# A change to a kernel

A Trainium2 kernel in Tile. Each change is traced through the code before it is run; then its result is given, and at the end why.

## The inputs

From the reference program:

~~~python
D_MODEL = 1024
BATCH = 1
SEQ = 1024
DEPTH = 2
HEAD_DIM = 64
A_WIDTH = D_MODEL // 2
A_HEADS = A_WIDTH // HEAD_DIM
CHUNK = 128
B_WIDTH = D_MODEL // 2
CONV_WIDTH = 31
IN_WIDTH = 2 * A_WIDTH + 2 * B_WIDTH
ATTN_HEADS = D_MODEL // HEAD_DIM
DILATED_PATTERNS = ((128, 1), (512, 4), (2048, 16))
BLOCK = 128
ROPE_THETA = 10000.0
D_FF = 2816
FFN_CONV_WIDTH = 3
EPS = 1e-6
NEG = -1e30
kernel_name = 'hybrid_gmlp_conformer_dilated_attn_block'
_drawn_inputs = setup_inputs
def setup_inputs(seed: int = 0) -> dict:
    key = jax.random.key(seed)
    keys = iter(jax.random.split(key, 32))
    n_even = (DEPTH + 1) // 2
    n_odd = DEPTH // 2
    f32 = jnp.float32
    def nrm(shape, scale):
        return jax.random.normal(next(keys), shape, f32) * scale
    def gain(shape):
        return 1.0 + nrm(shape, 0.02)
    return {
        'x': nrm((BATCH, SEQ, D_MODEL), 1.0),
        'even_norm_g': gain((n_even, D_MODEL)),
        'even_w_in': nrm((n_even, D_MODEL, IN_WIDTH), D_MODEL ** -0.5),
        'even_b_in': nrm((n_even, IN_WIDTH), 0.02),
        'even_v_ln_g': gain((n_even, A_WIDTH)),
        'even_v_ln_b': nrm((n_even, A_WIDTH), 0.02),
        'even_w_s': nrm((n_even, A_HEADS, CHUNK, CHUNK), CHUNK ** -0.5),
        'even_b_s': gain((n_even, A_HEADS, CHUNK)),
        'even_conv_w': nrm((n_even, CONV_WIDTH, B_WIDTH), CONV_WIDTH ** -0.5),
        'even_conv_b': nrm((n_even, B_WIDTH), 0.02),
        'even_conv_ln_g': gain((n_even, B_WIDTH)),
        'even_conv_ln_b': nrm((n_even, B_WIDTH), 0.02),
        'even_w_out': nrm((n_even, A_WIDTH + B_WIDTH, D_MODEL), (A_WIDTH + B_WIDTH) ** -0.5),
        'odd_norm_g': gain((n_odd, D_MODEL)),
        'odd_w_qkv': nrm((n_odd, D_MODEL, 3 * D_MODEL), D_MODEL ** -0.5),
        'odd_w_o': nrm((n_odd, D_MODEL, D_MODEL), D_MODEL ** -0.5),
        'ffn_norm_g': gain((DEPTH, D_MODEL)),
        'ffn_w_up': nrm((DEPTH, D_MODEL, 2 * D_FF), D_MODEL ** -0.5),
        'ffn_conv_w': nrm((DEPTH, FFN_CONV_WIDTH, 2 * D_FF), FFN_CONV_WIDTH ** -0.5),
        'ffn_conv_b': nrm((DEPTH, 2 * D_FF), 0.02),
        'ffn_w_down': nrm((DEPTH, D_FF, D_MODEL), D_FF ** -0.5),
        'final_norm_g': gain((D_MODEL,)),
    }
def setup_inputs(seed=0):
    import zlib
    import numpy as np
    out = dict(_drawn_inputs(seed))
    spreads = {}
    factors = {'even_norm_g': 3.247,
     'even_b_in': 3.333,
     'even_v_ln_g': 8.0,
     'even_v_ln_b': 8.0,
     'even_b_s': 6.438,
     'even_conv_b': 3.103,
     'even_conv_ln_g': 5.223,
     'even_conv_ln_b': 6.072,
     'odd_norm_g': 8.0,
     'ffn_norm_g': 3.229,
     'ffn_conv_b': 3.214,
     'final_norm_g': 2.74}
    for name, (base, spread) in spreads.items():
        noise = np.random.default_rng([zlib.crc32(name.encode()), seed]).standard_normal(out[name].shape)
        drawn = base * np.exp(spread * noise) if base else spread * noise
        out[name] = jnp.asarray(drawn.astype(out[name].dtype))
    for name, factor in factors.items():
        out[name] = (out[name] * factor).astype(out[name].dtype)
    return out
~~~

## The kernel

This version passes the check below. Parts that the changes do not touch are left out, as marked.

~~~python
from collections import deque
from contextlib import ExitStack
import numpy as np
import concourse.bass as bass
import concourse.tile as tile
from concourse import mybir
from concourse.masks import make_identity
from concourse._compat import with_exitstack
F32 = mybir.dt.float32
F32R = mybir.dt.float32r
AF = mybir.ActivationFunctionType
ALU = mybir.AluOpType
P = 128
D = 1024
S = 1024
NT = S // P
KT = D // P
HALF = 512
DEPTH = 2
AW = 512
# ... lines 21 to 34 stand in the diff
V_LAG = 11
MIX_LAG = 8
# ... lines 37 to 43 stand in the diff
D_TAIL = 4
LEADS = (4, 6)
START_AT = 8
class Ticker:
    def __init__(self):
        self.t = 0
        self.due = {}
        self.hooks = []
    def after(self, n, fn, late=0):
        self.due.setdefault(self.t + n, []).append((late, len(self.due), fn))
    def tick(self, n=1):
        for _ in range(n):
            self.t += 1
            for _, _, fn in sorted(self.due.pop(self.t, []), key=lambda e: e[0]):
                fn()
            for h in self.hooks:
                h()
    def until(self, cond):
        guard = 0
        while not cond():
            self.tick()
            guard += 1
            assert guard < 10000
    def drain(self):
        while self.due:
            self.tick()
class Meter:
    def __init__(self, eng, fixed, per_elem):
        self.eng, self.fixed, self.per_elem = eng, fixed, per_elem
        self.backlog = 0.0
    def __getattr__(self, name):
        fn = getattr(self.eng, name)
        def call(*args, **kw):
            dst = kw["out"] if "out" in kw else args[name == "bn_stats"]
            n = 1
            for d in dst.shape[1:]:
                n *= d
            self.backlog += self.fixed + self.per_elem * n
            return fn(*args, **kw)
        return call
    def step(self, us):
        self.backlog = max(0.0, self.backlog - us)
@with_exitstack
def block_kernel(ctx, tc, io, out):
    nc = tc.nc
    ctx.enter_context(tc.manual_schedule())
    tk = Ticker()
    vec = Meter(nc.vector, 0.12, 1.06e-3)
    pool = Meter(nc.gpsimd, 0.12, 2.25e-3)
    tk.hooks.append(lambda: (vec.step(1.28), pool.step(1.3)))
    after, tick = tk.after, tk.tick
    cpool = ctx.enter_context(tc.tile_pool(name="cpool", bufs=1))
    smpool = ctx.enter_context(tc.tile_pool(name="smpool", bufs=6))
    hpool = ctx.enter_context(tc.tile_pool(name="hpool", bufs=H_TILES))
    spool = ctx.enter_context(tc.tile_pool(name="spool", bufs=S_TILES))
    pspool = ctx.enter_context(
        tc.tile_pool(name="pspool", bufs=8, space=bass.MemoryType.PSUM))
    dpool = ctx.enter_context(
        tc.tile_pool(name="dpool", bufs=1, space=bass.MemoryType.DRAM))
    uid = [0]
    def nm(base):
        uid[0] += 1
        return f"{base}_{uid[0]}"
    def stile(shape=(P, D), dt=F32, name="s"):
        return spool.tile(list(shape), dt, tag="s", name=nm(name))
    def bank(name="ps"):
        return pspool.tile([P, HALF], F32, tag="ps", name=nm(name))
    def htile(shape=(P, 2, D), dt=F32R, name="h"):
        return hpool.tile(list(shape), dt, tag="h", name=nm(name))
    def hpair(shape, name):
        t = htile([P, 2, int(np.prod(shape[1:]))], name=name)
        if len(shape) == 2:
            return t[:, 0, :], t[:, 1, :]
        a, b = shape[1:]
        return tuple(t[:, z, :].rearrange("p (a b) -> p a b", a=a, b=b) for z in range(2))
    ident = cpool.tile([P, P], F32, tag="ident", name="ident")
    make_identity(nc, ident)
    mhalf = cpool.tile([P, 4], F32, tag="mhalf", name="mhalf")
    nc.gpsimd.memset(mhalf, -0.5)
    def param(key, shape, l=None):
        t = cpool.tile(list(shape), F32, tag=key, name=nm(key))
        nc.sync.dma_start(t, io[key] if l is None else io[key][l])
# ... lines 126 to 131 left out
        (eng or vec).tensor_tensor(lo, src, f32v(hi), op=ALU.subtract)
# ... lines 133 to 135 left out
    class Weights:
        def __init__(self, groups):
# ... lines 138 to 141 left out
            self.raws = deque()
            self.parts = deque()
            self.lo_eng = None
        def fetch(self):
            if self.nf < len(self.items):
# ... lines 147 to 149 left out
                self.raws.append(raw)
        def split_next(self, now=False):
# ... lines 152 to 155 left out
            raw = self.raws.popleft()
# ... lines 157 to 165 left out
            self.parts.append((hi, lo))
        def take(self, spread, delay=0):
            n = self.sizes[self.gi]
            self.gi += 1
            while len(self.parts) < n:
                self.split_next(True)
            ws = [self.parts.popleft() for _ in range(n)]
            if self.gi < len(self.sizes):
                left = self.sizes[self.gi] - len(self.parts)
                for i in range(left):
# ... lines 176 to 185 left out
    def inv_sqrt_newton(sm, v, y0, t, y):
# ... lines 187 to 192 left out
        vec.tensor_scalar(sm[:, t], sm[:, t], -0.5, 1.5, op0=ALU.mult, op1=ALU.add)
# ... lines 194 to 203 left out
    class Normed:
# ... lines 205 to 217 left out
        def wait(self, t):
            tk.until(lambda: self.done[t] == 4)
            return self.at(t)
        def wait_tile(self, i):
            tk.until(lambda: self.done[i // 4] > i % 4)
            return self.at(i // 4)
    def rms_start(x_t):
# ... lines 225 to 227 left out
        def mean():
            vec.tensor_scalar(sm[:, 1:2], sm[:, 0:1], 1.0 / D, EPS,
                              op0=ALU.mult, op1=ALU.add)
# ... lines 231 to 234 left out
    def rms_scale(xn, sm, x_t, gb, on_pool):
        if on_pool:
            nc.scalar.activation(xn, x_t, AF.Copy, scale=sm[:, 4:5])
# ... lines 238 to 241 left out
    def norm_tile(i, x_t, gb, hT, on_pool, start=False):
# ... lines 243 to 249 left out
        def d():
            st["ps"] = []
            for b in range(2):
# ... lines 253 to 256 left out
                st["ps"].append(ps)
        def e():
            c0 = (i % 4) * P
            src = st["ps"]
            if hT.raw is not None:
                hT.raw[i] = r = stile([P, 2, HALF], name="xr")
                for b, ps in enumerate(src):
                    nc.scalar.copy(r[:, b, :], ps)
                src = [r[:, b, :] for b in range(2)]
            for b, ps in enumerate(src):
                hh, hl = hT.block(i // 4, b)
                v = ps.rearrange("p (k t) -> p k t", k=4)
                split(v, hh[:, :, c0:c0 + P], hl[:, :, c0:c0 + P])
            hT.done[i // 4] += 1
        if start:
            after(1, a, 3)
            after(2, lambda: st["mean"](), 1)
            after(3, c)
            after(3, d)
            after(4, e, 2)
            return
        after(1, a)
        after(2, lambda: st["mean"]())
        after(3, c)
        after(4 + extra, d)
        after(5 + extra, e)
    def first_half(hT, ws, outs):
        for q in range(2):
            x = hT.wait_tile(2 * q + 1)
            cs = slice(q * 256, q * 256 + 256)
            for n, (wh, wl) in enumerate(ws):
                whv = wh.rearrange("p (k c) -> p k c", k=KT)
                wlv = wl.rearrange("p (k c) -> p k c", k=KT)
                if q == 0:
                    outs[(n, 0)] = bank("psu")
                for k in range(KT):
                    mm3(outs[(n, 0)][:, cs], (whv[:, k, :], wlv[:, k, :]),
                        x(k, cs), k == 0, k == KT - 1)
                    if k % 4 == 3:
                        yield
    def up_units(hT, ws, outs, done=None, early=False):
        if early:
            yield from first_half(hT, ws, outs)
            for n in range(len(ws)):
                after(1, lambda n=n: done(n, 0))
        for t in range(1 if early else 0, 2):
            x = hT.wait(t)
            for n, (wh, wl) in enumerate(ws):
                whv = wh.rearrange("p (k c) -> p k c", k=KT)
                wlv = wl.rearrange("p (k c) -> p k c", k=KT)
                ps = bank("psu")
                outs[(n, t)] = ps
                for k in range(KT):
                    mm3(ps, (whv[:, k, :], wlv[:, k, :]), x(k), k == 0, k == KT - 1)
                    if k == KT - 1 and done is not None:
                        after(1, lambda n=n, t=t: done(n, t))
                    if k % 2 == 1:
                        yield
    def drive(gen):
        for _ in gen:
            tick()
    def down_units(acts, ws, xs, then=None, to=None):
        to = to or xs
        n = len(ws)
        for i in range(NT):
            for t in range(2):
                sl = slice(t * HALF, (t + 1) * HALF)
                ps = bank("psd")
                for j in range(n):
                    ah, al = acts[j]
                    mm3(ps, (ah(i), al(i)), (ws[j][0][:, sl], ws[j][1][:, sl]),
                        j == 0, j == n - 1)
                    if j % 2 == 1 and j < n - 1:
                        yield
                after(1, lambda i=i, sl=sl, ps=ps: vec.tensor_tensor(
                    to[i][:, sl], ps, xs[i][:, sl], op=ALU.add))
                yield
            if then is not None:
                after(1, lambda i=i: then(i))
    def down_group(*args, **kw):
        drive(down_units(*args, **kw))
# ... lines 338 to 388 stand in the diff
            def done(n, t, c=c, outs=outs, st=st):
                if n != 1:
                    return
                sl = slice(t * HALF, (t + 1) * HALF)
                if t == 0:
                    st["sig"], st["h"] = stile(name="sig"), stile(name="h")
                nc.scalar.activation(st["sig"][:, sl], outs[(1, t)], AF.Sigmoid,
                                     bias=b_in[:, 12 + c:13 + c])
                vec.scalar_tensor_tensor(
                    st["h"][:, sl], outs[(0, t)], b_in[:, 8 + c:9 + c], st["sig"][:, sl],
                    op0=ALU.add, op1=ALU.mult)
                if t == 1:
                    queue_conv(c, st["h"])
            drive(up_units(hT, weights.take(3, 0 if c else W_DELAY), outs, done, c == 0))
        vgb = stile([P, 2, AW], name="vgb")
        vbi = stile([P, 2, AW], name="vbi")
        for r in range(2):
            nc.sync.dma_start(vgb[:, r, :], io["vln"][r:r + 1, :].partition_broadcast(P))
        nc.sync.dma_start(vbi[:, 0, :], io["b_v"][0:1, :].partition_broadcast(P))
        vhs = [(stile([P, NT, P], F32R, name="vh"), stile([P, NT, P], F32R, name="vl"))
               for _ in range(NC4)]
        v_done = [0]
        v_tmp = [None]
        def v_chain(i, ps):
            if i % 2 == 0:
                v_tmp[0] = stile([P, 2, AW], name="vn")
            sm = smpool.tile([P, 16], F32, tag="sm2", name=nm("sm2"), bufs=3)
            z = y = v_tmp[0][:, i % 2, :]
            def a():
                vec.tensor_tensor(z, ps, vbi[:, 0, :], op=ALU.add)
                nc.scalar.activation(z, z, AF.Gelu_apprx_tanh)
            def b():
                vec.bn_stats(sm[:, 0:6], z)
                vec.bn_aggr(sm[:, 6:8], sm[:, 0:6])
                vec.tensor_scalar_add(sm[:, 8:9], sm[:, 7:8], EPS)
                inv_sqrt_seed(sm, col(8), col(9))
            def c():
                inv_sqrt_newton(sm, col(8), col(9), col(10), col(11))
                vec.tensor_scalar(y, z, sm[:, 6:7], sm[:, 11:12],
                                        op0=ALU.subtract, op1=ALU.mult)
                pool.tensor_tensor(y, y, vgb[:, 0, :], op=ALU.mult)
                pool.tensor_tensor(y, y, vgb[:, 1, :], op=ALU.add)
            def d():
                for p4 in range(NC4):
                    hi_of(vhs[p4][0][:, i, :], y[:, p4 * P:(p4 + 1) * P])
                for p4 in range(NC4):
                    lo_of(vhs[p4][1][:, i, :], y[:, p4 * P:(p4 + 1) * P], vhs[p4][0][:, i, :])
                v_done[0] += 1
            after(1, a)
            after(2, b)
            after(4, c, -1)
            after(V_LAG, d)
# ... lines 441 to 447 stand in the diff
            ps = bank("psv")
            for k in range(KT):
                wh, wl = ws[k // 2]
                sl = slice((k % 2) * AW, (k % 2 + 1) * AW)
                mm3(ps, x(k, cs), (wh[:, sl], wl[:, sl]), k == 0, k == KT - 1)
                if k % 2 == 1:
# ... lines 454 to 460 stand in the diff
            out=wsT_r, in_=wsT_r, compare_op=ALU.is_ge, fill=0.0, base=0,
            pattern=[[0, A_HEADS], [1, P]], channel_multiplier=-1)
        wsh = stile([P, A_HEADS, P], F32R, name="wsh")
        wsl = stile([P, A_HEADS, P], F32R, name="wsl")
        after(4, lambda: split(wsT_r, wsh, wsl))
        us = {}
        yas = {}
        def mix_pair(c):
            st = {}
            def a():
                vh, vl = vhs[c]
                st["ps"] = []
                for e in range(2):
                    hh = 2 * c + e
                    ps = bank("psm")
                    ch = slice(e * HD, (e + 1) * HD)
                    mm3(ps, (wsh[:, hh, :], wsl[:, hh, :]), (vh[:, :, ch], vl[:, :, ch]),
                        True, True)
                    st["ps"].append(ps)
            def b():
                st["mixed"] = mixed = stile([P, NT, P], name="mixed")
                for e in range(2):
                    hh = 2 * c + e
                    nc.scalar.activation(
                        mixed[:, :, e * HD:(e + 1) * HD],
                        st["ps"][e].rearrange("p (c d) -> p c d", d=HD),
                        AF.Identity, bias=bs[:, hh:hh + 1])
            def d():
                st["pt"] = []
                for t in range(2):
                    pt = bank("pst")
                    for i in range(4):
                        nc.tensor.transpose(pt[:, i * P:(i + 1) * P],
                                            st["mixed"][:, 4 * t + i, :], ident)
                    st["pt"].append(pt)
            def e():
                u = us[c]
                for t in range(2):
                    sl = slice(t * HALF, (t + 1) * HALF)
                    vec.tensor_tensor(u[:, sl], st["pt"][t], u[:, sl], op=ALU.mult)
                yh, yl = hpair([P, S], "ya")
                split(u, yh, yl)
                yas[c] = tok_view(yh, yl)
            after(MIX_LAG + 1, a)
            after(MIX_LAG + 2, b)
            after(MIX_LAG + 4, d)
            after(MIX_LAG + 5, e)
        for c in range(NC4):
            outs = {}
            def done(n, t, c=c, outs=outs):
                if t == 0:
                    us[c] = stile(name="u")
                sl = slice(t * HALF, (t + 1) * HALF)
                nc.scalar.activation(us[c][:, sl], outs[(0, t)], AF.Gelu_apprx_tanh,
                                     bias=b_in[:, c:c + 1])
                if t == 1:
                    mix_pair(c)
            drive(up_units(hT, weights.take(2), outs, done))
        weights.lo_eng = None
        ybs = {}
        def yb_chain(t):
            yns = [None] * 4
            sm = smpool.tile([P, 48], F32, tag="sm4", name=nm("sm4"), bufs=1)
            st = {"ps": []}
            def turn(q):
                i = 4 * t + q
                ps = bank("psc")
                for c in range(NC4):
                    nc.tensor.transpose(ps[:, c * P:(c + 1) * P],
                                        accs[c][:, i * P:(i + 1) * P], ident)
                st["ps"].append(ps)
            def stats(q):
                vec.bn_stats(sm[:, 6 * q:6 * q + 6], st["ps"][q])
                vec.bn_aggr(sm[:, 24 + 2 * q:26 + 2 * q], sm[:, 6 * q:6 * q + 6])
            def inv():
                var = sm[:, 24:32].rearrange("p (q e) -> p q e", e=2)[:, :, 1]
                vec.tensor_scalar_add(sm[:, 32:36], var, EPS)
                inv_sqrt_seed(sm, slice(32, 36), slice(36, 40))
            def root():
                inv_sqrt_newton(sm, slice(32, 36), slice(36, 40), slice(40, 44), slice(44, 48))
                mean = sm[:, 24:32].rearrange("p (q e) -> p q e", e=2)[:, :, 0]
                vec.scalar_tensor_tensor(sm[:, 32:36], mean, -1.0, sm[:, 44:48],
                                         op0=ALU.mult, op1=ALU.mult)
            def rows(q):
                if q % 2 == 0:
                    st["yn"] = stile([P, 2, AW], name="yn")
                yns[q] = yn = st["yn"][:, q % 2, :]
                nc.scalar.activation(yn, st["ps"][q], AF.Identity,
                                     bias=sm[:, 32 + q:33 + q], scale=sm[:, 44 + q:45 + q])
            def back(cp):
                yb = stile([P, 2, HALF], name="yb")
                pbs = []
                for e in range(2):
                    c = 2 * cp + e
                    pb = bank("psb")
                    for q in range(4):
                        nc.tensor.transpose(pb[:, q * P:(q + 1) * P],
                                            yns[q][:, c * P:(c + 1) * P], ident)
                    pbs.append(pb)
                def act():
                    for e in range(2):
                        c = 2 * cp + e
                        nc.scalar.activation(yb[:, e, :], pbs[e], AF.Silu,
                                             bias=clnb[:, c:c + 1], scale=clng[:, c:c + 1])
                def spl():
                    yh = stile([P, 2, HALF], F32R, name="ybh")
                    yl = stile([P, 2, HALF], F32R, name="ybl")
                    split(yb, yh, yl)
                    ybs[(t, cp)] = (yh, yl)
                after(1, act)
                after(2, spl)
            for q in range(4):
                after(1 + q // 2, lambda q=q: turn(q))
                after(2 + q // 2, lambda q=q: stats(q), 1)
            after(4, inv)
            after(5, root)
            for q in range(4):
                after(6 + q // 2, lambda q=q: rows(q))
# ... lines 579 to 585 stand in the diff
                started.append(tk.t)
                yb_chain(0)
                after(4, lambda: yb_chain(1))
        tk.hooks.append(yb_hook)
        xb = [htile([P, 2, D], F32, "x") for _ in range(2)]
        xs = [xb[i // 2][:, i % 2, :] for i in range(4)] + [stile(name="x") for _ in range(4)]
        for i in range(NT):
            nc.sync.dma_start(xs[i], x_src[i * P:(i + 1) * P, :])
        for ks in ((0, 1), (2, 3)):
            tk.until(lambda: all(k in yas for k in ks))
            down_group([yas[k] for k in ks], weights.take(4), xs)
        tk.until(lambda: len(ybs) == 4)
        tk.hooks.remove(background)
        tk.hooks.remove(yb_hook)
        def yb_view(c):
            def pick(part):
                return lambda i: ybs[(i // 4, c // 2)][part][
                    :, c % 2, (i % 4) * P:(i % 4 + 1) * P]
            return pick(0), pick(1)
        late()
        down_group([yb_view(k) for k in range(NC4)], weights.take(4), xs, then(xs))
    def act_dram(l):
        return dpool.tile([NPAIR, P, S], F32, tag=f"act{l}", name=f"act{l}")
    def ffn_up(l, acts):
        fcw = param("fcw", [P, 2 * NPAIR, 3], l)
        fcb = param("fcb", [P, 2 * NPAIR], l)
        raws = {}
        first = []
        def fetch(j):
            if j < NPAIR:
                raws[j] = (stile(name="wr"), stile(name="wr"))
                for n in range(2):
                    src = io["w_up"][l, j + n * NPAIR].rearrange("p k c -> p (k c)")
                    nc.sync.dma_start(raws[j][n], src)
        def base(y, c, m, sl):
            nc.scalar.activation(y[:, sl], c, AF.Identity, bias=fcb[:, m:m + 1],
                                 scale=fcw[:, m, 2:3])
        def taps(y, c, before, m, sl):
            for tap in (1, 0):
                s = 2 - tap
                w = fcw[:, m, tap:tap + 1]
                o = sl.start
                if before is not None:
                    vec.scalar_tensor_tensor(
                        y[:, o:o + s], before[:, HALF - s:], w, y[:, o:o + s],
                        op0=ALU.mult, op1=ALU.add)
                vec.scalar_tensor_tensor(
                    y[:, o + s:o + HALF], c[:, :HALF - s], w, y[:, o + s:o + HALF],
                    op0=ALU.mult, op1=ALU.add)
        halves = (slice(0, HALF), slice(HALF, S))
        class Conv:
            def __init__(self, j):
                self.j, self.y, self.c, self.n = j, {}, {}, 0
            def put(self, n, t, c):
                if n not in self.y:
                    self.y[n] = stile(name="y")
                m = self.j + n * NPAIR
                self.c[(n, t)] = c
                base(self.y[n], c, m, halves[t])
                taps(self.y[n], c, self.c.get((n, 0)) if t else None, m, halves[t])
                self.n += 1
                if n == 0 and t == 1:
                    after(3, lambda: nc.scalar.activation(self.y[0], self.y[0], AF.Silu))
                if self.n == 4:
                    after(6, self.gate)
            def gate(self):
                vec.tensor_tensor(self.y[1], self.y[0], self.y[1], op=ALU.mult)
                after(1, lambda: nc.sync.dma_start(acts[self.j], self.y[1]))
        def view(part):
            return part.rearrange("p (k c) -> p k c", k=4)
        def start():
            fetch(0)
            def part():
                hi, lo = stile(dt=F32R, name="wh"), stile(dt=F32R, name="wl")
                raw = raws[0][len(first)]
                hi_of(hi, raw)
                after(1, lambda hi=hi, lo=lo, raw=raw: lo_of(lo, raw, hi))
                first.append((hi, lo))
            after(START_AT, part)
            after(START_AT + 2, part)
            after(START_AT + 4, lambda: fetch(1))
        def plain(hT):
            tk.until(lambda: len(first) == 2 and 1 in raws)
# ... lines 669 to 676 left out
        def plan(j, lead, lag=0):
# ... lines 678 to 685 left out
            def sums():
# ... lines 687 to 689 left out
                pool.tensor_tensor(s12[:, 0, :], v[:, 0, :], v[:, 1, :], op=ALU.add)
# ... lines 691 to 720 left out
        tails = deque()
# ... lines 722 to 736 left out
        class Pair:
            def __init__(self, j, hT):
                self.hT, self.o, self.cv, self.sn = hT, prep[j], Conv(j), {}
            def part(self, key, e):
                return self.o[key][0][:, e, :], self.o[key][1][:, e, :]
            def snap(self, key):
                self.sn[key] = stile([P, HALF], name="sn")
                nc.scalar.copy(self.sn[key], self.b)
            def p12(self, late=0):
# ... lines 746 to 749 left out
                def c11():
                    vec.tensor_tensor(self.a, self.a, self.sn["p1"], op=ALU.add)
# ... lines 752 to 756 left out
            def p57(self):
# ... lines 758 to 761 left out
                def c22():
                    self.e = bank("pse")
                    vec.tensor_tensor(self.e, self.c, self.sn["u3"], op=ALU.add)
                    self.sn["e"] = self.e
                after(2, c22)
            def p4(self):
                tk.until(lambda: "u3" in self.sn)
# ... lines 769 to 771 left out
            def p3(self):
                tk.until(lambda: "e" in self.sn and "s4" in self.o)
                hl = self.o["s4"]
                product(self.c, (hl[:, 0, :], hl[:, 1, :]), self.hT.block(1, 1), False, True)
                def c12():
                    vec.tensor_tensor(self.c, self.c, self.sn["u2"], op=ALU.add)
                    after(1, lambda: self.cv.put(0, 1, self.c))
                after(1, c12)
        def run(hT):
# ... lines 781 to 806 left out
            tails.extend((two.p4, two.p3))
            for j in range(3, NPAIR):
# ... lines 809 to 814 left out
                while tails:
                    tails.popleft()()
                p.p6()
                p.p57()
                tails.extend((p.p4, p.p3))
            return tails
        return start, run
    def ffn_down(l, acts, x_src, tails, then, late):
# ... lines 823 to 846 left out
        todo_f, todo_p = deque(steps), deque(steps)
        def ahead(n_f, n_p, done):
            while todo_f and len(steps) - len(todo_f) < done + n_f:
                fetch(*todo_f.popleft())
            while todo_p and len(steps) - len(todo_p) < done + n_p:
                part(*todo_p.popleft())
# ... lines 853 to 861 left out
        def finish(p, i, banks):
            t = 4 * p + i
            for h in range(2):
                sl = slice(h * HALF, (h + 1) * HALF)
                vec.tensor_tensor(xs[t][:, sl], banks[h], xs[t][:, sl], op=ALU.add)
# ... lines 867 to 870 left out
        while tails:
            tails.popleft()()
        done = 0
        for p in range(2):
# ... lines 875 to 882 left out
            for k, i in order:
                if k > seen:
# ... lines 885 to 892 left out
                    tk.until(lambda: (p, k) in w_op)
# ... lines 894 to 901 left out
    def attention(x_dram, hT, then, late):
        o_dram = dpool.tile([KT, P, S], F32, tag="o_dram", name="o_dram")
        l_dram = dpool.tile([KT, 16, P], F32, tag="l_dram", name="l_dram")
# ... lines 905 to 917 left out
        def lazy(name):
            box = []
            def get():
                if not box:
                    box.append(stile(name=name))
                return box[0]
            return get
        def rotate(raw, fin):
# ... lines 926 to 936 left out
            def add():
                vec.tensor_tensor(raw(), raw(), st["sw"], op=ALU.add)
# ... lines 939 to 947 left out
            after(8, add)
# ... lines 949 to 956 left out
        def prepare(hp):
            sets[hp] = {}
            def fin_k(kh, kl):
                k2 = [(hpair([P, S], "k") if e or hp % 2 else (stile(dt=F32R, name="k"), stile(dt=F32R, name="k")))
# ... lines 961 to 991 left out
        def scores(hp, e, qi, p):
# ... lines 993 to 1000 left out
            for a, w in ((0, min(n, cut)), (cut, n - cut)):
# ... lines 1002 to 1007 left out
                pss.append((a, w, ps))
            def top():
                for a, w, ps in pss:
                    vec.tensor_tensor_reduce(
                        out=p[:, a:a + w], in0=ps[:, :w],
                        in1=mask[:, S - n + a:S - n + a + w],
                        op0=ALU.add, op1=ALU.max, scale=1.0,
# ... lines 1015 to 1018 left out
            def ex():
                c = e * 8 + qi
                nc.scalar.activation(p, p, AF.Exp, bias=sm[:, 2:3], scale=0.125,
# ... lines 1022 to 1033 left out
        for (hp, e, j), gi in first.items():
            s_at.setdefault(gi - LEAD, []).append((hp, e, j, 0))
            s_at.setdefault(gi - LEAD + 1, []).append((hp, e, j, 1))
        ptiles = {}
        def do_scores(hp, e, j, odd):
            n0, n1 = P * (2 * j + 1), P * (2 * j + 2)
            if not odd:
                if n0 + n1 <= S:
# ... lines 1042 to 1070 left out
        def value(hp, e, j, g):
# ... lines 1072 to 1085 left out
            if j in (2, 1) and g == j:
# ... lines 1087 to 1089 left out
                def ev():
                    vec.tensor_tensor(o, po[HD:P, :], o, op=ALU.add)
# ... lines 1092 to 1124 left out
        def o_split(hp, o):
            oh, ol = hpair([P, S], "o")
# ... lines 1127 to 1137 left out
        def all_units():
# ... lines 1139 to 1148 left out
            for i in range(NT):
                xs.append(xb[i // 2][:, i % 2, :] if i < 4 else stile(name="x"))
                after(1, lambda i=i: nc.sync.dma_start(xs[i], x_dram[i * P:(i + 1) * P, :]))
            while any(k not in o_acts for k in O_GROUPS[0]):
# ... lines 1153 to 1157 left out
        def feed(n):
            state["want"] += n
            while state["done"] < state["want"] and not state["end"]:
# ... lines 1161 to 1165 left out
        while state["done"] < n_units * AHEAD:
            feed(1)
            tick()
        tk.until(lambda: "v" in sets[0])
# ... lines 1170 to 1175 left out
        for gi, step in enumerate(steps):
            hp = step[0]
            for a in s_at.get(gi, ()):
                tk.until(lambda: "q" in sets[a[0]])
# ... lines 1180 to 1195 left out
        while not state["end"]:
# ... lines 1197 to 1199 left out
        for n, ks in enumerate(O_GROUPS[1:]):
            tk.until(lambda: all(k in o_acts for k in ks))
            if ks is O_GROUPS[-1]:
                late()
            down_group([o_acts[k] for k in ks], weights.take(4), xs if n == 0 else xn,
                       then(xn) if ks is O_GROUPS[-1] else None, to=xn)
# ... lines 1206 to 1208 left out
    def mix_groups():
        w_in = [io["w_in"][m].rearrange("p k c -> p (k c)") for m in range(16)]
        g = [[w_in[8 + c], w_in[12 + c]] for c in range(NC4)]
        g += [[io["w_v"][k] for k in range(4)]]
        g += [[w_in[c]] for c in range(NC4)]
# ... lines 1214 to 1222 left out
    x_drams = {ph: dpool.tile([S, D], F32, tag=f"x_{ph}", name=f"x_{ph}")
# ... lines 1224 to 1233 left out
    def final(xs):
        gb = load_gain(4)
        def f(i):
# ... lines 1237 to 1243 left out
            def mean():
                vec.tensor_scalar(sm[:, 6:7], sm[:, 0:1], 1.0 / D, EPS,
                                  op0=ALU.mult, op1=ALU.add)
                vec.scalar_tensor_tensor(sm[:, 1:2], sm[:, 5:6], 1.0 / D, sm[:, 6:7],
                                         op0=ALU.mult, op1=ALU.add)
# ... lines 1249 to 1262 left out
    for i in range(NT):
        xt = stile(name="x0")
        nc.sync.dma_start(xt, io["x"][i * P:(i + 1) * P, :])
        xs.append(xt)
# ... lines 1267 to 1272 left out
    cw = param("cw", [P, NC4, CONV_W])
    cb = param("cb", [P, NC4])
    clng = param("clng", [P, NC4])
    clnb = param("clnb", [P, NC4])
# ... lines 1277 to 1282 left out
    tk.until(lambda: hT.done[0] >= 2 and len(weights.parts) == 2)
# ... lines 1284 to 1311 left out
    tk.drain()
def shape_constants():
    d = np.arange(P)[:, None] + (S - P) - np.arange(S)[None, :]
# ... lines 1315 to 1319 left out
    ang = np.arange(S, dtype=np.float32)[None, :] * inv[:, None]
# ... lines 1321 to 1325 left out
def layout(i):
# ... lines 1327 to 1335 left out
    a = {
# ... lines 1337 to 1346 left out
        "cw": i["even_conv_w"][0].reshape(CONV_W, NC4, P).transpose(2, 1, 0),
# ... lines 1348 to 1359 left out
def kernel(**inputs):
# ... lines 1361 to 1371 left out
    out = nc.dram_tensor("out_0_dram", (S, D), F32, kind="ExternalOutput").ap()
# ... lines 1373 to 1375 left out
    return r.results[0]["out_0_dram"].reshape(1, S, D)
~~~

## The check

Each version is built for the chip and then run in the instruction-level simulator with its race detector on. The run must end, and the outputs must be finite and agree with the reference within bounds. A version can fail by a data race, a semaphore race, a deadlock, NaN or inf, wrong values, a read of memory that it has not written, or a refusal by the build. The simulator fills memory that was never written with NaN and refuses most reads of bytes that still belong to an earlier tile. Tile gives a tile its slot at its first write; tiles of one tag take their slots in the order in which the code first writes them, while other ready work may be reordered; a deadlock over slots is found when the kernel is built. The race detector takes semaphore waits and drains, with what follows from them, as order. Queue order serves between TensorE's matmuls and transposes, except in the row-tile case below; on another engine it does not order a compute instruction's write after an earlier compute instruction's read, whatever the distance. It also counts as data races, when nothing orders them, two engines on one PSUM bank and 32-partition quadrant, reads included; two matmuls from different row tiles of one tiling mode into one bank and quadrant; and two Pool instructions in which different Q7 cores both read or both write the same 16 partitions, the cores being counted from each operand's start partition. A wait on an engine's compute instruction covers its earlier compute instructions. Most reads of SBUF or PSUM bytes last written under another tensor's name are refused, padding included.

## Change 1, to the kernel above

~~~diff
--- before.py
+++ after.py
@@ -21,14 +21,15 @@
 NC4 = AW // P
 A_HEADS = 8
 CONV_W = 31
-POOL_TAPS = (0, 10, 11, 19)
 HD = 64
 D_FF = 2816
 NPAIR = D_FF // P
 EPS = 1e-6
 NEG = -1e30
 O_GROUPS = ((0, 1, 2), (3, 4), (5, 6, 7))
-OWN_ACC = (2, 3)
+DMA_TAPS = (0, 13, 14, 15)
+DMA_PACE = 2
+DMA_STEPS = 6
 NORM_POOL = 6
 N_EXTRA = 4
 N_EXTRA2 = 2
@@ -37,7 +38,7 @@
 W_AT = 6
 W_DELAY = 6
 U_AHEAD = 16
-V_SLACK = [1.0, 0]
+V_SLACK = 1.0
 LAST_RATE = 0.6
 H_TILES = 14
 S_TILES = 23
@@ -338,51 +339,60 @@
     def tok_view(hi, lo):
         return (lambda i: hi[:, i * P:(i + 1) * P], lambda i: lo[:, i * P:(i + 1) * P])
     def mix(x_src, hT, then, late):
-        accs, pool_todo, conv_todo = [], deque(), deque()
-        counts = {}
-        slack = [1.1, 1.5]
+        accs, conv_todo = [], deque()
+        dma_todo, dma_last = {}, {}
+        left = [0]
+        slack = [1.1]
+        sides = dpool.tile([NC4, P, S], F32, tag="sides", name="sides")
         def queue_conv(c, h):
             acc = stile(name="acc")
             accs.append(acc)
             nc.scalar.activation(acc, h, AF.Identity, bias=cb[:, c:c + 1],
                                  scale=cw[:, c, CONV_W - 1:CONV_W])
-            n = POOL_TAPS[c]
-            counts[c] = n
-            own = c in OWN_ACC
-            side = []
-            def pool_tap(j):
+            taps = list(range(CONV_W - 2, -1, -1))
+            n = DMA_TAPS[c]
+            def dma_tap(j):
                 s = CONV_W - 1 - j
-                if own and not side:
-                    side.append(stile(name="side"))
-                    pool.memset(side[0][:, :s], 0.0)
-                    nc.scalar.activation(side[0][:, s:], h[:, :S - s], AF.Copy,
+                t = stile(name="tap")
+                start = len(dma_todo[c]) == n - 1
+                if start:
+                    pool.memset(t[:, :s], 0.0)
+                    nc.scalar.activation(t[:, s:], h[:, :S - s], AF.Copy,
                                          scale=cw[:, c, j:j + 1])
                 else:
-                    to = side[0] if own else acc
-                    t = stile(name="tap")
                     nc.scalar.activation(t, h, AF.Copy, scale=cw[:, c, j:j + 1])
-                    pool.tensor_tensor(to[:, s:], t[:, :S - s], to[:, s:], op=ALU.add)
-                counts[c] -= 1
+                def add():
+                    if start:
+                        nc.gpsimd.dma_start(sides[c], t)
+                    else:
+                        nc.gpsimd.dma_start(sides[c][:, s:], t[:, :S - s], accum_op=ALU.add)
+                    if not dma_todo[c]:
+                        after(1, close)
+                after(1, add)
+            def close():
+                t = stile(name="side")
+                nc.gpsimd.dma_start(t, sides[c])
+                def merge():
+                    conv_todo.append(lambda: vec.tensor_tensor(acc, t, acc, op=ALU.add))
+                    left[0] -= 1
+                after(2 * DMA_STEPS, merge)
             def dve_tap(j):
                 s = CONV_W - 1 - j
                 vec.scalar_tensor_tensor(
                     acc[:, s:], h[:, :S - s], cw[:, c, j:j + 1], acc[:, s:],
                     op0=ALU.mult, op1=ALU.add)
-            def ready():
-                return counts[c] == 0
-            taps = list(range(CONV_W - 2, -1, -1))
-            for j in taps[:n]:
-                pool_todo.append(lambda j=j: pool_tap(j))
-            for j in taps[n:]:
-                conv_todo.append(((lambda: True) if own else ready, lambda j=j: dve_tap(j)))
-            if own:
-                conv_todo.append((ready, lambda: vec.tensor_tensor(
-                    acc, side[0], acc, op=ALU.add)))
+            left[0] += n > 0
+            dma_todo[c] = deque(lambda j=j: dma_tap(j) for j in taps[:n])
+            dma_last[c] = tk.t
+            conv_todo.extend(lambda j=j: dve_tap(j) for j in taps[n:])
         def background():
-            while pool_todo and pool.backlog < slack[1]:
-                pool_todo.popleft()()
-            while conv_todo and vec.backlog < slack[0] and conv_todo[0][0]():
-                conv_todo.popleft()[1]()
+            ready = [c for c in dma_todo if dma_todo[c] and tk.t >= dma_last[c] + DMA_STEPS]
+            if ready and tk.t >= max(dma_last.values()) + DMA_PACE:
+                c = min(ready, key=lambda c: (dma_last[c], c))
+                dma_last[c] = tk.t
+                dma_todo[c].popleft()()
+            while conv_todo and vec.backlog < slack[0]:
+                conv_todo.popleft()()
         tk.hooks.append(background)
         for c in range(NC4):
             outs, st = {}, {}
@@ -441,7 +451,7 @@
         weights.lo_eng = pool
         ws = weights.take(3)
         after(U_AHEAD, weights.split_next)
-        slack[:] = V_SLACK
+        slack[0] = V_SLACK
         for i in range(NT):
             x = hT.wait(i // 4)
             cs = slice((i % 4) * P, (i % 4 + 1) * P)
@@ -454,7 +464,7 @@
                     if k == KT - 1:
                         v_chain(i, ps)
                     tick()
-        slack[:] = [1.1, 1.5]
+        slack[0] = 1.1
         wsT_r = stile([P, A_HEADS, P], name="wsr")
         nc.sync.dma_start(wsT_r, io["w_sT"])
         nc.gpsimd.affine_select(
@@ -579,7 +589,7 @@
             after(8, lambda: back(0))
             after(9, lambda: back(1))
         def conv_finished():
-            return not pool_todo and not conv_todo
+            return not left[0] and not conv_todo
         started = []
         def yb_hook():
             if not started and conv_finished():
~~~

### Trace

1. The diff, hunk by hunk.
   - Constants: `POOL_TAPS` and `OWN_ACC` go. `DMA_TAPS = (0, 13, 14, 15)`, `DMA_PACE = 2` and `DMA_STEPS = 6` come, and `V_SLACK` becomes a float.
   - `mix`: a DRAM tile `sides` of [4, 128, 1024] F32 in `dpool`. Pool adds become GpSimd DMAs with `accum_op=ALU.add`. `side` is now an "s" tile loaded back by `close`. `background` is rewritten.
   - V phase: `slack[0] = V_SLACK`, later `slack[0] = 1.1`.
   - `conv_finished` tests `left[0]` instead of `pool_todo`.

2. Names. `slack` is a one-element list, and both later assignments use index 0. The only printed uses of the removed names are removed with them; left-out lines cannot be checked for others. `left[0] += n > 0` parses as adding the comparison, so c = 0 adds 0 and c = 1, 2, 3 add 1 each. `max(dma_last.values())` on an empty dict would raise, but `if ready and ...` short-circuits before the first `queue_conv`.

3. Taps by hand for c = 1. `taps` is 29 down to 0, and `taps[:13]` is 29 to 17. `popleft()()` removes the entry before calling it, so on the first call `len(dma_todo[1])` is 12, equal to n - 1, and `start` is true. There j = 29 and s = 1: Pool clears `t[:, :1]`, and ScalarE writes `t[:, 1:]` from `h[:, :1023]`. The whole row is written. Next is j = 28, s = 2: `t` is the full scaled row, and `sides[1][:, 2:] += t[:, :1022]`, both 1022 wide. Last is j = 17, s = 13: 1011 elements on both sides. DVE takes `taps[13:]`, 16 down to 0, which is 17 taps. Together with tap 30 in the initial activation that makes 31. For c = 2 it is 14 + 16 + 1 and for c = 3 it is 15 + 15 + 1; c = 0 keeps 30 + 1. The sum is complete.

4. Can `close` run twice, or before the last add? `add` runs one tick after its tap, and a tap of the same channel comes at least 6 ticks later by `tk.t >= dma_last[c] + DMA_STEPS`. The second-to-last `add` therefore still sees one entry in the deque, and only the last sees it empty. `after(1, close)` fires once, one tick after the last accumulate is issued. Here `start` and `t` are locals of each call, so the closures hold the right tiles.

5. Legality of the DMAs. The Trainium skill's page on DMA puts accumulation on SWDGE only, issued from GpSimd, and these are `nc.gpsimd.dma_start`. The operands are F32 on both sides, so there is no cast; SBUF dim 0 is the partition and the DRAM rows are [128, S-s]. No destination element is named twice inside one DMA. PSUM is not involved.

6. Are the accumulates into the same DRAM bytes ordered? The same page warns that an accumulate reads its destination and writes it later, that the queue orders nothing, and that the earlier DMA's semaphore must be waited for. No explicit wait is written. However, `sides` is a pool tile, and Tile tracks RAW, WAR and WAW through each tile's access history and emits the semaphores. Accumulate k+1 overlaps accumulate k as a write after write: for s = 2 then s = 3, columns 3 to 1023. `close` reads all of `sides[c]`, a RAW on the latest writes. The six-tick gap is pacing only and proves nothing. What closes the question is that every access goes through `sides`, `t` and `acc`, with no manual address or `tile_critical` around them. `ctx.enter_context(tc.manual_schedule())` governs instruction order; nothing printed shows it dropping dependencies.

7. Unwritten bytes? The first store writes `sides[c]` completely, all 1024 columns of 128 rows, before any accumulate reads it. `close` reads that same range into all of `t`. `merge` reads `t` and `acc`. In later taps all 1024 columns of `t` are written and only `[:S - s]` read. `h` is complete, since `queue_conv` is called only at `t == 1`, after both halves are written. No NaN source appears.

8. Engine neighbours. Pool memset and ScalarE write disjoint columns of the first tap tile; the DMA reads both, so it waits on two producers. A reused tap slot has its last reader in a DMA, whose completion the release covers. The removed Pool adds carried the old `ready` gate on `acc`. Now only the initial activation, DVE taps and `merge` write `acc`, the latter all on VectorE, ordered by Tile's tracking.

9. Could the 23 "s" slots deadlock? Ticks: the four conv units take 16 each (0-64), V takes 8 × 4 (64-96), U takes 4 × 8 (96-128). Channels 1, 2, 3 tap roughly from 39, 55, 71, each every 6 ticks, ending near 111, 133, 155. A tap tile is allocated at one tick and its DMA issued the next, so about one is open in program order.
   - Near tick 93: 4 `acc`, at most 3 `h`, 8 of `vhs`, 2 `vn`, `vgb` and `vbi`, 1 tap: 20. The old form could add two `side` tiles here.
   - Near tick 117: 4 `acc`, 2 `h`, 1 tap, 1 `side`, 6 of `vhs`, `wsh` and `wsl`, 3 `us`, 1 `mixed`: 20.
   - Near tick 128 with the four `x` stiles: 4 `acc`, 2 `h`, 1 tap, 1 `side`, 4 of `vhs`, 2 of `ws`, 2 `us`, 4 `x`: 20.
   Any "s" tiles of `Weights` are in left-out lines, so the margin is not exact. The longer `h1` and `h2` lifetimes are offset by the two `side` tiles that no longer stay from the start.

10. Correction to step 9: DVE also holds `h`, through FIFO `conv_todo`, so `h` may outlast the DMA taps; that held in the old form too, with a nearly equal count (78 new DVE taps against 80).

11. Termination. `merge` appends its add before `left[0] -= 1`, so `not left[0] and not conv_todo` cannot hold with a merge missing. Channel 3 merges near 155 + 2 + 12 = 169, after the two first down groups end near 160. The remaining wait `tk.until(lambda: len(ybs) == 4)` ticks on with `background` still hooked, far below 10000. `yb_hook` is installed after U, when all four channels are queued, so `accs[c]` exists.

12. Weighing. Tap arithmetic, operands, closures and termination hold. The riskiest access is `nc.gpsimd.dma_start(sides[c][:, s:], t[:, :S - s], accum_op=ALU.add)` against its predecessor; `sides = dpool.tile(...)` closes it by making each overlap a tracked write. Second is slot pressure, a possible build deadlock that the printed counts do not reach. The forecast is that it passes.

Verdict before the run: it passes the check (chance of passing: 79 in 100).

### Result

The version passed the check.

## Why change 1 passed

A near version deadlocked:

~~~text
DeadlockException: Deadlock detected!
Tile vl_128_927 (needed by I-1088, InstTensorTensor from kernel.py::83) is waiting for a slot of tag 's' of pool 'spool' (bufs=23); all of that tag's slots are held by acc_117_911, acc_72_484, acc_83_615, acc_97_756, h_109_836, h_80_552, h_92_687, side_118_912, side_84_616, side_98_757, vbi_120_916, vgb_119_915, vh_121_920, vh_123_922, vh_125_924, vh_127_926, vl_122_921, vl_124_923, vl_126_925, vn_133_964, vn_141_1056, wr_113_866, wr_131_945.
If the tiles on a line above must be live at the same time, raise bufs= for their tag or give some of them another tag.
  line 1377, in kernel: with tile.TileContext(nc) as tc:
~~~

From that version to this one (the hunks that bear on the fault; one other is left out):

~~~diff
--- before.py
+++ after.py
@@ -344,31 +344,37 @@
         left = [0]
         slack = [1.1]
+        sides = dpool.tile([NC4, P, S], F32, tag="sides", name="sides")
         def queue_conv(c, h):
             acc = stile(name="acc")
             accs.append(acc)
-            side = stile(name="side") if DMA_TAPS[c] else None
             nc.scalar.activation(acc, h, AF.Identity, bias=cb[:, c:c + 1],
                                  scale=cw[:, c, CONV_W - 1:CONV_W])
             taps = list(range(CONV_W - 2, -1, -1))
             n = DMA_TAPS[c]
-            left[0] += n
             def dma_tap(j):
                 s = CONV_W - 1 - j
-                if len(dma_todo[c]) == n - 1:
-                    pool.memset(side[:, :s], 0.0)
-                    nc.scalar.activation(side[:, s:], h[:, :S - s], AF.Copy,
+                t = stile(name="tap")
+                start = len(dma_todo[c]) == n - 1
+                if start:
+                    pool.memset(t[:, :s], 0.0)
+                    nc.scalar.activation(t[:, s:], h[:, :S - s], AF.Copy,
                                          scale=cw[:, c, j:j + 1])
+                else:
+                    nc.scalar.activation(t, h, AF.Copy, scale=cw[:, c, j:j + 1])
+                def add():
+                    if start:
+                        nc.gpsimd.dma_start(sides[c], t)
+                    else:
+                        nc.gpsimd.dma_start(sides[c][:, s:], t[:, :S - s], accum_op=ALU.add)
+                    if not dma_todo[c]:
+                        after(1, close)
+                after(1, add)
+            def close():
+                t = stile(name="side")
+                nc.gpsimd.dma_start(t, sides[c])
+                def merge():
+                    conv_todo.append(lambda: vec.tensor_tensor(acc, t, acc, op=ALU.add))
                     left[0] -= 1
-                    return
-                t = stile(name="tap")
-                nc.scalar.activation(t, h, AF.Copy, scale=cw[:, c, j:j + 1])
-                def add():
-                    nc.gpsimd.dma_start(side[:, s:], t[:, :S - s], accum_op=ALU.add)
-                    left[0] -= 1
-                    if not dma_todo[c]:
-                        after(DMA_STEPS, lambda: conv_todo.append(lambda: vec.tensor_tensor(
-                            acc, side, acc, op=ALU.add)))
-                        after(DMA_STEPS, lambda: left.__setitem__(0, left[0] - 1))
-                after(1, add)
+                after(2 * DMA_STEPS, merge)
             def dve_tap(j):
                 s = CONV_W - 1 - j
~~~

The place where the near version failed is the 23 slots of tag `s` while `d` in `v_chain` first writes the `vl` tiles. `sides = dpool.tile([NC4, P, S], F32, tag="sides", name="sides")` keeps the partial sums out of that tag. The SBUF copy, `t = stile(name="side")` in `close`, appears only after a channel's last accumulate, near tick 113 for channel 1, when V is over.

The near version had `side = stile(name="side") if DMA_TAPS[c] else None`, which the first DMA tap wrote and the final add to `acc` released. Its message lists 4 `acc`, 3 `h`, 3 `side`, `vbi`, `vgb`, 4 `vh`, 3 `vl`, 2 `vn` and 2 `wr`: all 23, with `vl_128_927` waiting. The remaining taps that would free a `side` likely come later in code order, and first writes within a tag keep that order. Without the three `side` tiles the same moment needs 20, plus `vl_128_927` makes 21, plus one open tap 22. The deciding rule, that tiles of one tag get slots at first write in code order, is the check's; the holders come from the message. The deadlock was found at build, so nothing reached a chip.

The trace in hindsight. The forecast was right. Step 9 decided it, in part. Its tick counts and its sums of 20 recount correctly from the tiles it lists, but the near version's message shows two `wr` tiles held in tag `s` during V, which step 9 left to left-out lines. With them its tick-93 sum is 22 of 23, so by that count the margin there was one slot, not three. Step 12 put the accumulate order first; the near version shown failed on slots. Step 6 rested on Tile tracking DRAM tiles, and the pass settles that for the race detector only; chip behaviour is not run. Steps 3 and 11 recount: 31 taps per channel, last merge near 169.

To carry over. When a change moves a long-lived accumulator into or out of a shared tile tag, count every holder of that tag at the peak, weight tiles included, and ask whether the work that frees each one comes later in code order than the next first write.
